# A change to a kernel

A Trainium2 kernel in raw Bass. Each change is traced through the code before it is run; then its result is given, and at the end why.

## The inputs

From the reference program:

~~~python
D_MODEL = 1024
BATCH = 1
SEQ = 256
DEPTH = 2
HEAD_DIM = 64
N_HEADS = 4
MIX_WIDTH = N_HEADS * HEAD_DIM
N_BRANCH = 4
NORM_EPS = 1e-6
MASK_VALUE = -1e30
SB_QBLOCK = 128
RWKV_DECAY_LORA = 64
RWKV_AAA_LORA = 64
RWKV_MV_LORA = 32
RWKV_GATE_LORA = 128
RWKV_GN_EPS = 64e-5
MOBA_BLOCK = 256
MOBA_TOPK = 3
MOBA_QCHUNK = 32
ROPE_THETA = 500000.0
ROPE_DIM = HEAD_DIM // 4
HGRN_CHUNK = 16
D_FF = -(-(8 * D_MODEL) // (3 * 256)) * 256
SB_COLS = 3 * MIX_WIDTH
RWKV_COLS = 3 * MIX_WIDTH + RWKV_DECAY_LORA + RWKV_AAA_LORA + RWKV_GATE_LORA
MOBA_COLS = 3 * MIX_WIDTH
HGRN_COLS = 4 * MIX_WIDTH
SB_OFF = 0
RWKV_OFF = SB_OFF + SB_COLS
MOBA_OFF = RWKV_OFF + RWKV_COLS
HGRN_OFF = MOBA_OFF + MOBA_COLS
GATE_OFF = HGRN_OFF + HGRN_COLS
IN_COLS = GATE_OFF + N_BRANCH * D_MODEL
DEPTH_2 = 1
GRID_W = 64
CTX_LEN = 256
MLA_HEADS = 8
QK_NOPE = 128
QK_ROPE = 64
V_DIM = 128
Q_LORA = 384
KV_LORA = 256
ROPE_BASE = 10000.0
ROPE_PAIRS = QK_ROPE // 4
Q_BLOCK = 128
ML_HEADS = 4
def setup_inputs(seed=0):
    out = dict(first_inputs(seed))
    for name, value in second_inputs(seed + 1).items():
        if name != "x":
            out[name + "_2"] = value
    return out
def setup_inputs(seed=0):
    import zlib
    import numpy as np
    out = dict(_drawn_inputs(seed))
    spreads = {}
    factors = {'rwkv_k_k': 5.491,
     'rwkv_gn_w': 5.96,
     'rwkv_gn_b': 6.034,
     'rwkv_v0': 5.82,
     'hgrn_gn_g': 6.109,
     'final_g': 2.674,
     'ctx_2': 3.308,
     'b_mod_2': 3.99,
     'norm1_2': 8.0,
     'q_norm_2': 8.0,
     'w_uq_2': 3.894,
     'kv_norm_2': 8.0,
     'conv_b_2': 8.0,
     'ml_norm_2': 8.0,
     'ml_skip_2': 8.0,
     'norm2_2': 8.0,
     'final_norm_2': 2.803}
    for name, (base, spread) in spreads.items():
        noise = np.random.default_rng([zlib.crc32(name.encode()), seed]).standard_normal(out[name].shape)
        drawn = base * np.exp(spread * noise) if base else spread * noise
        out[name] = jnp.asarray(drawn.astype(out[name].dtype))
    for name, factor in factors.items():
        out[name] = (out[name] * factor).astype(out[name].dtype)
    return out
~~~

## The kernel

This version passes the check below. Parts that the changes do not touch are left out, as marked.

~~~python
from contextlib import ExitStack
import numpy as np
import concourse.bass as bass
from concourse import mybir
ALU = mybir.AluOpType
ACT = mybir.ActivationFunctionType
F32 = mybir.dt.float32
I32 = mybir.dt.int32
U32 = mybir.dt.uint32
AX = mybir.AxisListType.X
L = 2
DFF = 2816
# ... lines 13 to 24 left out
def constants():
    p = np.arange(128)[:, None]
    f = np.arange(128)[None, :]
    one = lambda c: np.asarray(c, np.float32) * np.ones((128, 128), np.float32)
    parts = {}
    parts["ident"] = one(p == f)
# ... lines 31 to 33 left out
    parts["rmask"] = np.concatenate([lt, le, lt, le], 1)
# ... lines 35 to 53 left out
    ch = np.arange(128) % 64
# ... lines 55 to 103 left out
CST_GROUPS = [["ident", "ones", "misc", "ge", "rmask"],
# ... lines 105 to 121 left out
class Line:
# ... lines 123 to 133 left out
    def wait_ge(self, *names):
        for name in names:
            if name is None or (not self.final and name not in self.table):
                continue
            self.wait_at(*self.table[name])
    def wait_at(self, sem, value):
        if self.seen.get(sem.name, 0) < value:
# ... lines 141 to 188 left out
    def wait_ge(self, sem, value):
        return Counted()
    def matmul(self, *a, **k):
        return Counted()
    def one(self, *a, **k):
        return Counted()
# ... lines 195 to 199 left out
def mix(mixers, fill, plan, rest=True):
    mixers, n = list(mixers), 0
    while mixers or (fill and rest):
        for gx in list(mixers) or [None]:
# ... lines 204 to 206 left out
            for _ in range(plan[min(n, len(plan) - 1)] if mixers else 1):
# ... lines 208 to 212 left out
def build(nc, a, outs, coff, ooff, ocols):
    with ExitStack() as ctx:
# ... lines 215 to 226 left out
        low = ctx.enter_context(nc.sbuf_tensor("low", [128, LOW], F32))
# ... lines 228 to 230 left out
        banks = [ctx.enter_context(nc.psum_tensor(f"ps{i}", [128, 512], F32)) for i in range(8)]
# ... lines 232 to 266 left out
        def c(name, i=None, w=128):
            g, o, n = coff[name]
            if i is None:
                return cst[g][:, o:o + n]
            return cst[g][:, o + i * w:o + (i + 1) * w]
# ... lines 272 to 274 left out
        flat = lambda z: z.rearrange("p a b -> p (a b)")
# ... lines 276 to 306 left out
        ys = [alloc(2, 256) for _ in range(3)]
# ... lines 308 to 330 left out
        mm_ = flat(R.M4)
# ... lines 332 to 348 left out
        R.D = flat(R.rp)[:, 0:1024].rearrange("p (a n) -> p a n", a=8)
        R.DT = flat(R.rp)[:, 1024:2048].rearrange("p (a n) -> p a n", a=8)
        R.X = flat(R.ene).rearrange("p (a n) -> p a n", a=8)
        R.S = alloc(2, 2, 64)
# ... lines 353 to 357 left out
        gx = [B.gates] + [alloc(8, 256) for _ in range(2)]
# ... lines 359 to 372 left out
        M.rq = flat(M.P)[:, 0:1024].rearrange("p (a n) -> p a n", a=4)
# ... lines 374 to 379 left out
        F.buf = [ralloc(2, 2048) for _ in range(3)]
# ... lines 381 to 387 left out
        sc2, gain_x, gain_c, z_col, mod_half = (alloc(8) for _ in range(5))
# ... lines 389 to 400 left out
        T.R, T.rs1, T.qrs, T.krs = T.sgz[:, 3, :], T.sgz[:, 4, :], T.sgz[:, 0, :], flat(T.sgz[:, 1:3, :])
# ... lines 402 to 407 left out
        T.buf = [ralloc_low(2, 2048) for _ in range(3)]
# ... lines 409 to 420 left out
        T.P = [alloc(2, 512) for _ in range(3)]
        T.qr = [T.P[0][:, i, :] for i in range(2)]
        T.kr = T.P[1][:, 0, 0:256]
        T.PT = [alloc(4, 256) for _ in range(3)]
# ... lines 425 to 452 left out
        E.h2t = halves(flat(E.h2))
        E.xs = alloc(8, 128)
        E.sq = flat(E.xs).rearrange("p (a n) -> p a n", a=4)
# ... lines 456 to 467 left out
        crow = flat(cc)
        top16 = flat(E.hid)
# ... lines 470 to 473 left out
        E.SGT = flat(E.bi).rearrange("p (a n) -> p a n", a=4)
        E.hT = flat(E.hid).rearrange("p (a n) -> p a n", a=8)
        E.y = [flat(E.hid) for _ in range(3)] + [flat(E.h2)[:, 0:1024]]
        E.g2b, E.fb = flat(E.SG), flat(E.Sm)
        E.ot = halves(flat(x))
        table, slot_of, bank_of = {}, {}, {}
        ps = lambda name: banks[bank_of.get(name, 0)][:, :]
        wslot = lambda name: slots[slot_of.get(name, 0)]
# ... lines 482 to 526 left out
        def sync_program(S):
            turn = {"n": 0}
            held, landed = {}, {}
            def load(name, *pieces, at=None):
# ... lines 531 to 534 left out
                S.wait_ge(held.get(i))
                for view, src in pieces:
                    S.e.dma_start(view(slots[i]), src).then_inc(s_slot[i], 16)
                    landed[i] = landed.get(i, 0) + 16
# ... lines 539 to 543 left out
            def units(l, c0, w, n):
                columns(f"{l}w{c0}", a["w_in"][l], 8, c0, w)
                for _ in range(n):
# ... lines 547 to 557 left out
                load(f"{l}b{n}", (lambda t: t[:, 0:2048], a["w_branch"][l, n]))
            def none(n):
                for _ in range(n):
                    yield
            S.e.dma_start(col[:, :], a["cols"]).then_inc(s_first, 16)
            S.e.dma_start(flat(x), a["x"]).then_inc(s_first, 16)
            for l in range(L):
                for c0, w in RP_LOADS:
                    columns(f"{l}w{c0}", a["w_in"][l], 8, c0, w)
                    if l == 0 and c0 == RP_LOADS[0][0]:
                        S.e.dma_start(cst0[:, :], a["cst0"]).then_inc(s_cst0, 16)
                if l == 0:
                    S.e.dma_start(early, a["early"]).then_inc(s_par, 16)
                    S.e.dma_start(late, a["late"]).then_inc(s_par, 16)
                    table["par"] = (s_par, 32)
                fill = [proj(l)] + [gate(l, n, ch) for n in (1, 0, 2, 3) for ch in range(2)]
                mix([none(RW_STEPS)], fill, RW_PLAN, False)
                branch(l, 1)
                mix([none(HG_STEPS), none(SB_STEPS), none(MO_STEPS)], fill, MX_PLAN)
                for n in (0, 2, 3):
                    branch(l, n)
                for half in range(2):
                    columns(f"{l}o{half}", a["w_out"][l], 8, 512 * half, 512)
                for m, j in enumerate(FJOBS):
                    if l == 0 and m % 2 and 2 < m < 27:
                        modulation_part((m - 3) // 2)
                    if j[0] == "f" and j[2] == 0:
                        load(fname(l, j), (lambda t: t, a["w_ffn_up"][l, j[1]]))
                    if j[0] == "d" and j[2] == 0:
                        half, kc = j[1]
                        nk = 8 if kc < 2 else 6
                        load(fname(l, j), (lambda t: t[:, 0:nk * 512],
                                           a["w_ffn_down"][l, half, :, 4096 * kc:4096 * kc + 512 * nk]))
            for nm, c0, w, N in IN2:
                for s0 in range(0, w, 512):
                    columns(f"t{nm}{s0}", a["w_in_2"], 8, c0 + s0, min(512, w - s0))
            for ch in range(2):
                columns(f"uq{ch}", a["w_uq_2"], 3, 768 * ch, 768)
            load("qkblk", (lambda t: t[:, 0:2048], a["qk_blocks"]))
            for ch in range(2):
                columns(f"ukv{ch}", a["w_ukv_2"], 2, 1024 * ch, 1024)
            for nm, c0, o in GATES2:
                columns(f"t{nm}{o}", a["w_in_2"], 8, c0 + o, 512)
            columns("to0", a["w_out_2"], 8, 0, 512)
            ring_ = [(turn["n"] + 1 + i) % NSLOT for i in range(NSLOT)]
            order = [5, 6, 7, 8] + ring_[:1] + [3, 4] + [9, 10] + ring_[1:]
            n = 0
            for g_ in range(4):
                for nm in ("gate", "up", "down"):
                    for k in range(8):
                        if n == 0:
                            S.wait_ge("cells.pe", "cells.v", "cells.a")
                        if n == 2:
                            columns("to1", a["w_out_2"], 8, 512, 512)
                        if n == 5:
                            S.wait_ge("yT7", "gates2.pe")
                        load(f"e{g_}{nm}{k}", (lambda t: t, a[f"w_e_{nm}_2"][g_, k]), at=order[n % len(order)])
                        n += 1
            for t in range(2):
                S.wait_ge(f"out{t}.v", f"out{t}.a")
                S.e.dma_start(outs[0, 128 * t:128 * t + 128, :], E.ot[:, t, :]).then_inc(s_out, 16)
            S.e.wait_ge(s_out, 32)
        def tensor_program(PE):
            turn = {"m": 0, "p": 0, "f": 0, "w": 0}
            pool = {"m": [0, 1, 2, 3, 4], "p": [5, 6, 7], "f": list(range(8)), "w": list(range(8))}
            freed = {}
            ident, ones = c("ident"), c("ones")
            def take_bank(i, made, release):
                PE.wait_ge(freed.get(i))
                bank_of[made] = i
                freed[i] = release
                return banks[i]
            def take(kind, made, release):
                which = pool[kind]
                turn[kind] += 1
                return take_bank(which[(turn[kind] - 1) % len(which)], made, release)
            def transposes(lst):
                for o, z in lst:
                    k = z.shape[0]
                    ins = PE.e.transpose(o, z, ident[0:k, 0:k])
# ... lines 638 to 643 stand in the diff
                PE.group(b[:, 0:N], [(ones, sq[:, i, :]) for i in range(n)]).then_inc(*PE(f"{name}.ss"))
            def units(l, nm, c0, w, parts):
                wt = halves(wslot(f"{l}w{c0}")[:, 0:8 * w], 8)
                PE.wait_ge(f"{l}w{c0}")
                o = 0
                for i, kind in enumerate(parts):
                    b = take("p", f"{l}{nm}{i}.ps", f"{l}{nm}{i}.out")
                    if kind == "c":
                        out = b[:, 0:256]
                        prs = [(wt[:, j, o:o + 128], B.h[:, j, :]) for j in range(8)]
                        o += 128
                    else:
                        t = int(kind)
                        out = b[:, 0:256]
                        prs = [(B.h[:, j, 128 * t:128 * t + 128], wt[:, j, o:o + 256]) for j in range(8)]
                        o += 256 if t == 1 else 0
                    PE.group(out, prs[0:4], end=False)
                    yield
                    PE.group(out, prs[4:8], first=False).then_inc(*PE(f"{l}{nm}{i}.ps"))
                    yield
                PE.mark(f"{l}w{c0}.used")
            def proj(l):
                for nm, c0, w, parts in IN1:
                    yield from units(l, nm, c0, w, parts)
            def gate(l, n, ch):
                yield from units(l, f"g{n}{ch}", gate_col(n, ch), 512, "cccc")
            def modulation():
                PE.wait_ge("cc")
                for g3 in range(3):
                    b = take_bank(5, f"mod{g3}.ps", f"mod{g3}.row")
                    for kq in range(4):
                        w = wslot(f"mod{g3}{kq}").rearrange("p (k j n) -> p k j n", k=2, j=4)
                        PE.wait_ge(f"mod{g3}{kq}")
                        for k in range(2):
                            for j in range(4):
                                ins = PE.e.matmul(b[32 * j:32 * j + 2, :], cc[:, 2 * kq + k, :], w[:, k, j, :],
                                                  start=kq == 0 and k == 0, stop=kq == 3 and k == 1)
                        ins.then_inc(*PE(f"mod{g3}{kq}.used"))
                        if kq == 3:
                            PE.mark(f"mod{g3}.ps")
                        yield
                    PE.wait_ge(f"mod{g3}.row")
                    b = take_bank(5, f"mod{g3}.t", f"mod{g3}.out")
                    transposes([(b[:, 128 * i:128 * i + 128], mrow[:, 128 * i:128 * i + 128])
                                for i in range(4)]).then_inc(*PE(f"mod{g3}.t"))
                    yield
            def rwkv(l):
                PE.wait_ge(f"{l}th", f"{l}th1")
                b = take("m", f"{l}lw.ps", f"{l}lw.out")
                for t in range(2):
                    ins = one(b[:, 256 * t:256 * t + 256], R.th[0:65, 128 * t:128 * t + 128], w2r[0:65, l, :])
                ins.then_inc(*PE(f"{l}lw.ps"))
                b = take("m", f"{l}av.ps", f"{l}av.out")
                for i in range(2):
                    ins = one(b[:, 256 * i:256 * i + 256], a2r[64:128, l, 128 * i:128 * i + 128], R.p[64:128, 6, :])
                ins.then_inc(*PE(f"{l}av.ps"))
                yield
                PE.wait_ge(f"{l}sg")
                b = take("m", f"{l}g.ps", f"{l}g")
                for i in range(2):
                    ins = one(b[:, 256 * i:256 * i + 256], g2r[:, l, 128 * i:128 * i + 128], R.sg)
                ins.then_inc(*PE(f"{l}g.ps"))
                yield
                if l:
                    PE.wait_ge(f"{l}p5")
                    b = take("m", f"{l}vv.ps", f"{l}vv")
                    PE.group(b[0:32, 0:256], [(v1r[:, i, :], R.v[:, i, :]) for i in range(2)]).then_inc(
                        *PE(f"{l}vv.ps"))
                    yield
                    PE.wait_ge(f"{l}vv")
                    b = take("m", f"{l}vg.ps", f"{l}vg")
                    for i in range(2):
                        ins = one(b[:, 256 * i:256 * i + 256], v2r[0:32, 128 * i:128 * i + 128], R.vv[0:32, :])
                    ins.then_inc(*PE(f"{l}vg.ps"))
                    yield
                PE.wait_ge(f"{l}kk2")
                b = take("m", f"{l}kn.ps", f"{l}kn")
                one(b[:, :], c("blk"), flat(R.t1)).then_inc(*PE(f"{l}kn.ps"))
                yield
                PE.wait_ge(f"{l}rk")
                b = take("m", f"{l}bo.ps", f"{l}bo")
                one(b[:, :], c("blk"), flat(R.t1)).then_inc(*PE(f"{l}bo.ps"))
# ... lines 726 to 745 left out
                for n, (hd, t) in enumerate(hc):
                    po, i = 64 * (hd % 2), hd // 2
                    b = take("m", f"{l}M{n}.ps", f"{l}M{n}")
                    for z in range(2):
                        ins = one(b[:, 256 * z:256 * z + 256], R.KB[po:po + 64, z, i, 128 * t:128 * t + 128],
                                  flat(R.AR[po:po + 64, i, t, :, :]))
# ... lines 752 to 829 left out
            def stick(l):
# ... lines 831 to 844 left out
                for pr in range(2):
# ... lines 846 to 852 left out
                    for hd in hds:
                        b, lk = bs[hd], K.lk[:, hd, :]
                        PE.e.matmul(b[:, 0:384], ge, lk, start=False, stop=False)
                        PE.e.matmul(b[:, 0:128], ident, c("negsb"), start=False, stop=False)
                        PE.e.matmul(b[:, 256:384], ident, c("negsb"), start=False, stop=False)
# ... lines 858 to 870 left out
            def moba(l):
# ... lines 872 to 879 left out
                for pr in range(2):
# ... lines 881 to 887 left out
                    for hd in hds:
                        PE.e.matmul(bs[hd][:, 0:128], ident, ng, start=False, stop=False)
                        PE.e.matmul(bs[hd][:, 256:384], ident, ng, start=False, stop=True).then_inc(*PE(f"{l}ms{hd}.ps"))
# ... lines 891 to 1011 left out
            for l in range(L):
# ... lines 1013 to 1037 left out
                for _ in range(2):
# ... lines 1039 to 1080 left out
            for m, part in PARTS:
                if m == "S":
                    sums("z1", fin_sq, 1, 256, "w")
                elif m == "M":
                    sums("fin", T.m1sq, 1, 256, "w")
                elif m == "Q":
# ... lines 1087 to 1110 left out
            for j in range(2):
                PE.wait_ge(f"qp{2 * j + 1}0")
                b = take("m", f"qr{j}.ps", f"qr{j}")
                one(b[:, :], c("arot"), flat(T.qpe[:, 2 * j:2 * j + 2, :])).then_inc(*PE(f"qr{j}.ps"))
# ... lines 1115 to 1174 left out
            def stats():
# ... lines 1176 to 1182 left out
                for _ in range(ST_LATE):
# ... lines 1184 to 1205 left out
                for y, nm, read in ((1, "bf", "lg"), (0, "bi", "gr")):
                    b = take_bank(7, f"{nm}.ps", read)
                    for d in range(2):
                        order = [0, 1, 2, 3] if d == 0 else V_ORDER
                        turned = ident if d == 0 else c("flip")
# ... lines 1211 to 1217 left out
                for d in range(2):
# ... lines 1219 to 1222 left out
                    for n, s_ in enumerate(srcs):
                        ins = one(b[:, 4 * n:4 * n + 4], s_, ident[32 * d:32 * d + 4, 32 * d:32 * d + 4])
# ... lines 1225 to 1228 left out
                one(b[:, 0:32], c("flip"), flat(T.XT[:, 1, :, :])).then_inc(*PE("gn.ps"))
# ... lines 1230 to 1241 left out
                one(b[:, 0:256], T.qk[:, i, :], T.xc[:, i, 256:512]).then_inc(*PE(f"tq{i}.ps"))
            for t in range(4):
                for hd in range(0, 4, 2):
                    b = take("m", f"v1{t}{hd}.ps", f"v1{t}{hd}")
                    for i in range(4):
                        PE.wait_ge(f"bd{2 * hd + i}")
                        ins = one(b[:, 128 * i:128 * i + 128],
                                  T.xm[:, 2 * hd + i, t // 2, 2 + 128 * (t % 2):130 + 128 * (t % 2)],
                                  T.BD[:, 2 * hd + i, :])
                    ins.then_inc(*PE(f"v1{t}{hd}.ps"))
            PE.mark("v1.pe")
            def cell(d, q):
                own, AE = 2 * q + d, T.AE[d, q]
                for hd in (q, q + 2):
                    PE.wait_ge("gn", f"tq{2 * hd + 1}", f"tq{2 * hd}")
                    b = take_bank(own, f"mb{d}{hd}.ps", f"mr{d}{hd}")
                    for t in range(2):
                        ins = one(b[:, 128 * t:128 * t + 128], stat(d, "M", t)[:, hd:hd + 1].to_broadcast([128, 128]),
                                  ident)
                    ins.then_inc(*PE(f"mb{d}{hd}.ps"))
                    if d == 0:
                        for s4 in range(0, 4, 2):
                            b_ = take_bank(4 + s4 // 2, f"sc{hd}{s4}.ps", f"sc{hd}{s4}")
                            for z in range(2):
                                ins = PE.group(b_[:, 256 * z:256 * z + 256],
                                               [(T.xc[:, 2 * hd + i, 128 * (s4 + z):128 * (s4 + z) + 128],
                                                 T.qT[:, 2 * hd + i, :]) for i in range(2)])
                            ins.then_inc(*PE(f"sc{hd}{s4}.ps"))
                    yield
                    yield
                    for t in range(2):
                        use = [0, 1] + ([2] if d == 0 and t == 0 else [2, 3] if (d == 0 or t == 0) else [3])
                        PE.wait_ge(f"ae{d}{hd}", "v1.all")
                        b = take_bank(own, f"ch{d}{hd}{t}.ps", f"ch{d}{hd}{t}")
                        PE.group(b[:, 0:257], [(AE[:, s4, 128 * t:128 * t + 128], T.v1[:, s4, hd, :])
                                               for s4 in use]).then_inc(*PE(f"ch{d}{hd}{t}.ps"))
                        yield
            mix([cell(d, q) for d, q in heads], fill, CE_PLAN, False)
            PE.mark("cells.pe")
            mix([iter(range(AHEAD))], fill, [1], False)
            for t in range(2):
                PE.wait_ge(f"hn{t}")
                for hh in range(2):
                    b = take("m", f"yt{t}{hh}.ps", f"yt{t}{hh}")
                    transposes([(b[:, 128 * i:128 * i + 128], T.hn[:, t, 512 * hh + 128 * i:512 * hh + 128 * i + 128])
                                for i in range(4)]).then_inc(*PE(f"yt{t}{hh}.ps"))
            mix([], fill, [1])
            PE.mark("gates2.pe")
            w = halves(wslot("to0")[:, 0:4096], 8)
            PE.wait_ge("to0")
            bs = [take_bank(i, f"tx{i}.ps", f"x2{i}") for i in range(4)]
            for k in range(8):
                PE.wait_ge(f"yT{k}")
                for i in range(4):
                    ins = PE.e.matmul(bs[i][:, 0:256], w[:, k, 128 * i:128 * i + 128], T.yT[:, k, :], start=k == 0,
                                      stop=k == 7)
                    if k == 7:
                        ins.then_inc(*PE(f"tx{i}.ps"))
            PE.mark("to0.used")
            w = halves(wslot("to1")[:, 0:4096], 8)
            PE.wait_ge("to1")
            bl = [take_bank(6 + t, f"lgt{t}.ps", f"logits{t}") for t in range(2)]
            def logits_of(i):
                PE.wait_ge(f"z{i}.x")
                for t in range(2):
                    ins = PE.e.matmul(bl[t][:, 0:16], E.h2[:, i, 128 * t:128 * t + 128], wrt[:, i, :], start=i == 0,
                                      stop=i == 7)
                    if i == 7:
                        ins.then_inc(*PE(f"lgt{t}.ps"))
            for i in range(4):
                b = take_bank(4 + i % 2, f"tx{4 + i}.ps", f"x2{4 + i}")
                PE.group(b[:, 0:256], [(w[:, k, 128 * i:128 * i + 128], T.yT[:, k, :]) for k in range(8)]).then_inc(
                    *PE(f"tx{4 + i}.ps"))
                if i == 3:
                    PE.mark("to1.used")
                logits_of(2 * i)
                logits_of(2 * i + 1)
            pool["m"], pool["p"] = [0, 1, 2, 3, 4], [5, 6, 7]
            b = take_bank(0, "tok.ss", "tok.sqrt")
            PE.wait_ge("sq7.x")
# ... lines 1322 to 1327 stand in the diff
            for hh in range(2):
                for t in range(2):
# ... lines 1330 to 1335 stand in the diff
            PE.wait_ge("bi0")
            one(bx[:, 0:128], ones[0:16, :], E.bi[0:16, 0, 0:128]).then_inc(*PE("bx0.ps"))
            PE.wait_ge("h211")
            def first_tokens(i):
                PE.wait_ge("Sm0")
                b = take_bank((2, 3, 6, 7)[i % 4], f"xs0{i}.ps", f"xs0{i}")
                gathered(b[:, 0:128], i, 0, 128).then_inc(*PE(f"xs0{i}.ps"))
            first_tokens(0)
            first_tokens(1)
            def slots_of_tokens():
                PE.wait_ge("bi1")
                one(bx[:, 128:512], ones[0:16, :], E.bi[0:16, 0, 128:512]).then_inc(*PE("bx.ps"))
                PE.wait_ge("bi2")
                one(by[:, :], ones[0:16, :], E.bi[0:16, 1, :]).then_inc(*PE("by.ps"))
            def tokens_of(g_, h):
                PE.wait_ge("Sm1")
                b = take_bank(h, f"xg{g_}{h}.ps", f"xg{g_}{h}")
                for i in range(4):
                    ins = gathered(b[:, 128 * i:128 * i + 128], 4 * h + i, 128 * g_, 128 * g_ + 128)
                ins.then_inc(*PE(f"xg{g_}{h}.ps"))
            def turned_weights(t):
                PE.wait_ge("SG")
                b = take_bank(4 + t, f"sgt{t}.ps", f"sgt{t}")
                transposes([(b[:, 128 * g_:128 * g_ + 128], E.SG[:, t, 128 * g_:128 * g_ + 128])
                            for g_ in range(4)]).then_inc(*PE(f"sgt{t}.ps"))
            def residual(t, hh):
                for i in range(4):
                    PE.e.matmul(banks[4 + 2 * t + hh][:, 128 * i:128 * i + 128], x[:, 4 * hh + i, 128 * t:128 * t + 128],
                                ident, start=False, stop=False)
            def row(name, bank, hh, column):
                b = take_bank(bank, f"{name}{hh}.ps", f"{name}{hh}")
                for i in range(4):
                    ins = one(b[:, 128 * i:128 * i + 128], column(4 * hh + i).to_broadcast([128, 128]), ident)
                ins.then_inc(*PE(f"{name}{hh}.ps"))
            between = {(0, "gate", i): (lambda i=i: first_tokens(i + 2)) for i in range(6)}
            between[0, "gate", 6] = slots_of_tokens
            for z in range(2):
                between[0, "up", 4 + z] = lambda z=z: turned_weights(z)
                between[0, "up", 6 + z] = lambda z=z: row("g2b", 6 + z, z, lambda i: mod[:, 40 + i, 0:1])
                for g_ in range(3):
                    between[g_, "down", z] = lambda g_=g_, z=z: tokens_of(g_ + 1, z)
                between[3, "down", z] = lambda z=z: row("fb", z, z, lambda i: pc("final_norm_2", i))
                for t in range(2):
                    between[1, "gate", 1 + 2 * t + z] = lambda t=t, z=z: residual(t, z)
            def stream(g_, nm, lhs, bs):
                for k in range(8):
                    w = wslot(f"e{g_}{nm}{k}").rearrange("p (e n) -> p e n", e=4)
                    PE.wait_ge(f"e{g_}{nm}{k}", f"xs0{k}" if (g_, nm) == (0, "gate") else None)
                    for ch in range(2):
                        for e_ in range(4):
                            ins = PE.e.matmul(bs[ch][32 * e_:32 * e_ + 32, :], lhs(k, e_),
                                              w[:, e_, 512 * ch:512 * ch + 512], start=k == 0, stop=k == 7)
                    ins.then_inc(*PE(f"e{g_}{nm}{k}.used"))
                    if (g_, nm, k) in between:
                        between[g_, nm, k]()
                    if g_ and nm == "gate" and k == 0:
                        combine(g_ - 1)
            def last_down(bs):
                for ch in range(2):
                    for n in range(4):
                        ld = f"e3down{4 * ch + n}"
                        w = wslot(ld).rearrange("p (k e n) -> p k e n", k=2, e=4)
                        PE.wait_ge(ld)
                        for z in range(2):
                            k = 2 * n + z
                            for e_ in range(4):
                                ins = PE.e.matmul(bs[ch][32 * e_:32 * e_ + 32, :], E.hT[:, k, 32 * e_:32 * e_ + 32],
                                                  w[:, z, e_, :], start=k == 0, stop=k == 7)
                        ins.then_inc(*PE(f"{ld}.used"))
                        if (3, "down", 4 * ch + n) in between:
# ... lines 1406 to 1411 stand in the diff
                    for t in range(2):
                        PE.wait_ge(f"y{g_}{ch}", "sgt0", "sgt1")
                        if g_ == 0:
                            take_bank(4 + 2 * t + ch, f"acc{t}{ch}.ps", f"os{t}{ch}")
                        ins = PE.e.matmul(banks[4 + 2 * t + ch][:, :], E.SGT[:, g_, 128 * t:128 * t + 128],
                                          E.y[g_][:, 512 * ch:512 * ch + 512], start=g_ == 0, stop=g_ == 3)
                        if g_ == 3:
                            ins.then_inc(*PE(f"acc{t}{ch}"))
            for g_ in range(4):
                mine = lambda k, e_: E.xs[:, k, 32 * e_:32 * e_ + 32]
                if g_:
                    PE.wait_ge(f"xg{g_}1")
                bs = [take_bank(ch, f"eg{g_}{ch}.ps", f"eg{g_}{ch}") for ch in range(2)]
                stream(g_, "gate", mine, bs)
                bs = [take_bank(2 + ch, f"eu{g_}{ch}.ps", f"eu{g_}{ch}") for ch in range(2)]
                stream(g_, "up", mine, bs)
                PE.wait_ge(f"eu{g_}1")
                for ch in range(2):
                    b = take_bank(ch, f"et{g_}{ch}.ps", f"et{g_}{ch}")
                    transposes([(b[:, 128 * i:128 * i + 128], E.hid[:, ch, 128 * i:128 * i + 128])
                                for i in range(4)]).then_inc(*PE(f"et{g_}{ch}.ps"))
                PE.wait_ge(f"et{g_}1")
                bs = [take_bank(2 + ch, f"ed{g_}{ch}.ps", f"y{g_}{ch}") for ch in range(2)]
                if g_ < 3:
                    stream(g_, "down", lambda k, e_: E.hT[:, k, 32 * e_:32 * e_ + 32], bs)
                else:
                    last_down(bs)
        def scalar_program(A):
            Exp, Ln, Copy, Tanh = ACT.Exp, ACT.Ln, ACT.Copy, ACT.Tanh
            def take_copy(out, z):
                return A.act(out, z, Copy)
            def squares(name, sq, src, D):
                A.act(sq, src, ACT.Square, scale=float(D) ** -0.5).then_inc(*A(f"{name}.sq"))
            def inverse_root(name, rs, eps=misc(1)):
                A.wait_ge(f"{name}.ss")
                A.act(rs, ps(f"{name}.ss")[:, 0:rs.shape[1]], Ln, bias=eps).then_inc(*A(f"{name}.ln"))
                A.act(rs, rs, Exp, scale=-0.5).then_inc(*A(f"{name}.rs"))
            def evict(l, nm, i, out, f=Copy, scale=1.0, bias=None, name=None):
                A.wait_ge(f"{l}{nm}{i}.ps")
                A.act(out, ps(f"{l}{nm}{i}.ps")[:, 0:256], f, scale=scale, bias=bias).then_inc(
                    *A(name or f"{l}{nm}{i}.out"))
            def input_unit(l, nm, i):
                if nm == "hq":
                    if i < 2:
                        evict(l, nm, i, B.hq[:, i, :])
                    else:
                        evict(l, nm, i, B.hf[:, i - 2, :], Exp, scale=-1.0)
                if nm == "hg":
                    if i < 2:
                        evict(l, nm, i, B.hi[:, i, :])
                    else:
                        evict(l, nm, i, B.hg[:, i - 2, :], Tanh, scale=0.5, name=f"{l}{nm}{i}.th")
                if nm == "sq":
                    evict(l, nm, i, B.sqk[:, i, :], scale=0.125 if i < 2 else 1.0)
                if nm == "sv":
                    evict(l, nm, i, B.sv[:, i, :])
                if nm == "mq":
                    evict(l, nm, i, B.mqk[:, i, :], scale=0.125 if i < 2 else 1.0)
                if nm == "mv":
                    evict(l, nm, i, B.mv[:, i, :])
            def late(n, done):
                for i in range(n):
                    yield
                    if i:
                        done(i - 1)
                    yield
                done(n - 1)
            def proj(l):
                for nm, c0, w, parts in IN1:
                    yield from late(len(parts), lambda i, nm=nm: input_unit(l, nm, i))
            def gate(l, n, ch):
                buf = B.mg if n == 1 else gx[max(n - 1, 0)]
                yield from late(4, lambda i: evict(l, f"g{n}{ch}", i, buf[:, 4 * ch + i, :], Tanh, scale=0.5))
            def none(n):
                for _ in range(n):
                    yield
            def modulation():
                for g3 in range(3):
                    yield from none(3)
                    A.wait_ge(f"mod{g3}.ps", "mrow")
# ... lines 1492 to 1615 left out
            def ffn(l):
                mods = modulation()
                for m in range(len(FJOBS)):
                    if m + 2 < len(FJOBS):
                        split(l, m + 2)
                    elif l == 1:
# ... lines 1622 to 1635 left out
            for l in range(L):
# ... lines 1637 to 1652 left out
                if l == 1:
                    A.e.dma_start(flat(T.ctxT), a["ctx"]).then_inc(s_ctx, 16)
# ... lines 1655 to 1860 left out
            for ch in range(2):
                for t in range(2):
                    A.wait_ge(f"acc{t}{ch}")
                    A.act(flat(E.xs)[:, 512 * ch:512 * ch + 512], banks[4 + 2 * t + ch][:, :], ACT.Square,
# ... lines 1865 to 1870 left out
        def vector_program(V):
# ... lines 1872 to 1890 left out
            def none(n):
                for _ in range(n):
# ... lines 1893 to 1912 left out
            def by_head(z):
                return flat(z).rearrange("p (g d) -> p g d", d=64)
# ... lines 1915 to 1926 left out
            def rwkv(l):
# ... lines 1928 to 1973 left out
                for n in range(8):
                    V.wait_ge(f"{l}M{n}.ps")
                    V.tt(R.M4[:, n, :], ps(f"{l}M{n}.ps")[:, :], c("rmask"), mul).then_inc(*V(f"{l}M{n}"))
# ... lines 1977 to 1983 left out
                V.tt(R.D, R.D, bc8(c("ident")), add).then_inc(*V())
                V.tt(R.DT, R.M4[:, :, 0:128], bc8(c("levt", 0)), mul).then_inc(*V())
                V.tt(R.DT, R.DT, bc8(c("ident")), add).then_inc(*V(f"{l}D00", f"{l}D01"))
# ... lines 1987 to 2022 left out
                variances(f"{l}y", R.y, True, halves(flat(R.Lm[:, 0:4, :])), R.st)
# ... lines 2024 to 2078 left out
            def hgrn(l):
                idb = c("ident").unsqueeze(1).to_broadcast([128, 4, 128])
# ... lines 2081 to 2096 left out
                for lev in range(1, 8):
                    m = 1 << (lev - 1)
                    part = lambda z, half: flat(z).rearrange("p (b k m) -> p b k m", k=2, m=m)[:, :, half, :]
# ... lines 2100 to 2187 left out
            def ffn(l):
# ... lines 2189 to 2208 left out
                for m, j in enumerate(FJOBS):
# ... lines 2210 to 2213 left out
                    elif l == 1:
# ... lines 2215 to 2450 left out
            def cell(d, q):
                AE, dn = T.AE[d, q], T.dn[d, q]
                for hd in (q, q + 2):
# ... lines 2454 to 2456 left out
                    mk = c("rmask", 1) if d == 0 else c("ge")
# ... lines 2458 to 2554 left out
            for g_ in range(4):
# ... lines 2556 to 2561 left out
                for ch in range(2):
# ... lines 2563 to 2565 left out
                    if g_ == 3:
                        V.wait_ge("fb1")
                        o = slice(512 * ch, 512 * ch + 512)
                        for t in range(2):
# ... lines 2570 to 2572 left out
                            V.tt(E.ot[:, t, o], banks[4 + 2 * t + ch][:, :], E.fb[:, o], mul).then_inc(*V())
# ... lines 2574 to 2578 left out
            V.stt(E.ot[:, 1, 512:1024], banks[7][:, :], E.sr[:, 1, 0:1], E.fb[:, 512:1024], mul, mul).then_inc(*V("out1.v"))
# ... lines 2580 to 2612 left out
        def _(e):
            start("sp", e, s_out, sync_program)
        @block.scalar
        def _(e):
            start("a", e, s_a, scalar_program)
        @block.vector
        def _(e):
            start("v", e, s_v, vector_program)
        @block.gpsimd
        def _(e):
            start("g", e, s_g, pool_program)
        @block.tensor
        def _(e):
# ... lines 2626 to 2735 left out
~~~

## The check

Each version is built for the chip and then run in the instruction-level simulator with its race detector on. The run must end, and the outputs must be finite and agree with the reference within bounds. A version can fail by a data race, a semaphore race, a deadlock, NaN or inf, wrong values, a read of memory that it has not written, or a refusal by the build. The simulator fills memory that was never written with NaN and refuses most reads of bytes that still belong to an earlier tile.

## Change 1, to the kernel above

~~~diff
--- before.py
+++ after.py
@@ -638,6 +638,10 @@
                 return ins
             def one(out, l, r):
                 return PE.e.matmul(out, l, r, start=True, stop=True)
+            def keep_busy(i, n):
+                PE.wait_ge(freed.get(i))
+                for _ in range(n):
+                    one(banks[i][:, 0:256], ident, c("rmask")[:, 0:256])
             def sums(name, sq, n, N, kind="m"):
                 PE.wait_ge(f"{name}.fold" if n == 1 else f"{name}.sq")
                 b = take(kind, f"{name}.ss", f"{name}.ln")
@@ -1322,6 +1326,7 @@
             for t in range(2):
                 ins = one(b[:, t:t + 1], E.sq[:, 0, 128 * t:128 * t + 128], ones[:, 0:1])
             ins.then_inc(*PE("tok.ss"))
+            keep_busy(5, 5)
             PE.wait_ge("aff")
             b = take_bank(7, "at.ps", "at")
             transposes([(b[0:16, 128 * t:128 * t + 128], E.aff[:, t, :]) for t in range(2)]).then_inc(*PE("at.ps"))
@@ -1330,6 +1335,7 @@
                     b = take_bank(2 * t + hh, f"h2{t}{hh}.ps", f"h2{t}{hh}")
                     transposes([(b[:, 128 * i:128 * i + 128], E.h2[:, 4 * hh + i, 128 * t:128 * t + 128])
                                 for i in range(4)]).then_inc(*PE(f"h2{t}{hh}.ps"))
+            keep_busy(5, 6)
             def gathered(out, i, lo, hi_):
                 return PE.group(out, [(E.h2t[:, t, 128 * i:128 * i + 128], E.Sm[:, t, lo:hi_]) for t in range(2)])
             bx, by = take_bank(4, "bx.ps", "Sm1"), take_bank(5, "by.ps", "SG")
@@ -1406,6 +1412,8 @@
                             between[3, "down", 4 * ch + n]()
                         if ch and n == 1:
                             combine(3, (0,))
+                        elif 3 <= 4 * ch + n < 7:
+                            keep_busy(0, 4)
                 combine(3, (1,))
             def combine(g_, halves_=(0, 1)):
                 for ch in halves_:
~~~

### Trace

1. The diff, hunk by hunk.
 - `keep_busy(i, n)`: waits on `freed.get(i)`, then issues n matmuls of `ident` against `c("rmask")[:, 0:256]` into columns 0:256 of bank i. No increment, no change to `freed` or `bank_of`.
 - After `tok.ss`: `keep_busy(5, 5)`.
 - After the four `h2{t}{hh}` transposes: `keep_busy(5, 6)`.
 - In `last_down`: `keep_busy(0, 4)` where `3 <= 4 * ch + n < 7` and the combine branch is not taken.

2. Operands. `ident` is 128 x 128 F32 in SBUF. `rmask` is `np.concatenate([lt, le, lt, le], 1)`, 512 columns, so 0:256 lies inside it. The output is 128 x 256 F32, 1024 bytes of a 2048-byte bank. The Trainium skill's PSUM page allows one matmul up to one bank of fp32, so the shape is legal. `one` is defined just above and `freed` in the enclosing function. In the counting pass `matmul` returns `Counted()`, so no attribute is missing.

3. Who writes `rmask`, and is it alive so late? `CST_GROUPS` puts it in the first group with `ident` and `ones`; `cst0` is loaded under `s_cst0` at the start. `cell` reads `c("rmask", 1)`, after nearly everything else, and `row` still uses `ident` in group 3. Printed loads after that go to slots through `at=`. The line placing slots 5 to 10 is left out, but no printed line writes the mask again.

4. First call. Which name does bank 5 hold? The loop `take_bank(4 + i % 2, f"tx{4 + i}.ps", f"x2{4 + i}")` runs i=0 bank 4, i=1 bank 5 (`x25`), i=2 bank 4, i=3 bank 5 (`x27`). Then `tok.ss` takes bank 0. So the call waits on `x27`, the release of `tx7`. The logits sit in banks 6 and 7. Could `x27` wait on something PE issues later? `logits_of(7)` already made PE wait for `z7.x`, and `sq7.x` was waited for too; `tx7.ps` itself is already issued. The five writes follow the declared last reader of bank 5.

5. Second call. Between the calls PE takes bank 7 for `at` and banks 0, 1, 2, 3 for `h2`. `freed[5]` remains `x27`, so the second wait adds nothing new. Next comes `take_bank(5, "by.ps", "SG")`, whose data is written by `one(by[:, :], ...)` with start=True over all 512 columns. Could a dummy write land over `by`? The dummies precede it on PE, and the skill's TensorE page says matmuls start and complete in program order. No reader of `by` is released before `by.ps`, so the filler is never seen.

6. Third call, trips by hand. Index 0: `between[3, "down", 0]` runs `row("fb", 0, 0, ...)`, setting `freed[0] = "fb0"`. Index 1: `fb1` in bank 1. Index 2: nothing. Index 3 (ch=0, n=3): filler. Index 4 (ch=1, n=0): filler. Index 5 (ch=1, n=1): `combine(3, (0,))`, so the `elif` is skipped. Index 6: filler. Index 7: none, then `combine(3, (1,))`.

7. Does filler damage open accumulation? The down groups are in banks 2 and 3 (`take_bank(2 + ch, f"ed{g_}{ch}.ps", ...)`), with k=0..7 across trips; bank 3's group is open at indices 4 and 6. The output sums live in banks 4 to 7, open since group 0. A start=True write clears bits only in its own 2 KiB bank, so bank 0 touches neither.

8. Does bank 0 have a pending reader? `eg30` was followed by `et30` and then `fb0`, each through `take_bank`. The filler waits for `fb0`, which is the registered release. The printed epilogue reads `banks[4 + 2 * t + ch]` and `banks[7]`, never bank 0.

9. Can waiting on `fb0` at index 3 close a cycle? `fb0.ps` is incremented at index 0, and `e3down3.used` is attached before the filler. The evicting line is left out. Printed: V has `V.wait_ge("fb1")` before forming `E.ot`, whose input needs the later combine. An eviction held behind `e3down3.used` would still be satisfied. Nothing printed puts it behind a later PE event.

10. Semaphore counts. The filler carries no `then_inc`, so every `PE(name)` value and each `mark` stays as before; `.used` is still attached to the real matmul ahead of it. Slot releases to SP are unchanged.

11. Weighing. The call 1 and 2 waits are for the same `x27` as the later `by` take. The riskiest access is the bank 0 filler inside the last down projection; it is closed by `PE.wait_ge(freed.get(i))` resolving to `fb0`. What remains is the unprinted position of that eviction and the unprinted placement of late slots. The forecast is a pass, with extra PE time only.

Verdict before the run: it passes the check (chance of passing: 91 in 100).

### Result

The version passed the check. It also gave the right result on a Trainium2 chip.

## Why change 1 passed

A near version failed with a data race:

~~~text
RaceCondition: Single-core race (core 0)
READ(low) without proper synchronization with prior op WRITE(low) which is DVE instruction #1205, but this READ is only synchronized with DVE instructions through #1204.
Prior Instruction I-5395 : DVE TensorTensor wait:S[s_v_results]>=1204 out=[dt.float32@low_set:[[15456, 128], [1, 512]]] in=[dt.float32@ps4_set:[[512, 128], [1, 512]], dt.float32@high_set+1024:[[27776, 128], [1, 512]]] op=AluOpType.mult  update:S[s_v_results]++1
[cut]
~~~

From that version to this one:

~~~diff
--- before.py
+++ after.py
@@ -642,5 +642,5 @@
                 PE.wait_ge(freed.get(i))
                 for _ in range(n):
-                    one(banks[i][:, 0:256], ident, flat(x)[:, 0:256])
+                    one(banks[i][:, 0:256], ident, c("rmask")[:, 0:256])
             def sums(name, sq, n, N, kind="m"):
                 PE.wait_ge(f"{name}.fold" if n == 1 else f"{name}.sq")
~~~

The easiest place to break is the operand that the filler matmuls read late in `last_down`. `combine(3, (0,))` runs at index 5, and its sums let DVE start the epilogue: `V.tt(E.ot[:, t, o], banks[4 + 2 * t + ch][:, :], E.fb[:, o], mul)`. `E.ot = halves(flat(x))`, so that store lands in `x`. PE then runs `keep_busy(0, 4)` at index 6, waiting only on `freed.get(0)`, which is `fb0`.

The near version streamed `flat(x)[:, 0:256]`. Its message names a TensorTensor mult from `ps4` into 512 columns of `low`, with the reader synchronized only through DVE #1204 and the write being #1205. That fits t=0, ch=0, whose destination covers those 256 columns. The reading instruction is cut off, so the index 6 filler is the likely one.

This version reads `c("rmask")[:, 0:256]`, a constant grouped with `ident`. No printed line writes it after its load, so no new DVE order is needed. The rule comes from the message: a read must be synchronized with the prior write.

The destination is safe too. Bank 0's last take is `fb0`, the open down group is in bank 3, and the output sums are in banks 4 to 7. The PSUM page limits what a starting matmul clears to its own bank and written quadrants.

The trace in hindsight. The forecast was right. Step 3 decided it by asking who writes `rmask` and whether it survives; steps 6 to 8 correctly close bank 0. The trace did not note that `E.ot` overlays `x`, and step 11 ranked the bank 0 destination as riskiest, while the near run failed on the source operand.

Step 3 is false in saying `cell` reads the mask "after nearly everything else": the two output projections, the routing and all four expert groups follow the cells. That read therefore does not show the mask alive at index 6. Step 3 also says that the printed loads after that go to slots through `at=`, but `columns("to1", a["w_out_2"], 8, 512, 512)`, issued after the wait on the cells, passes no `at=`.

Step 3 also rested on the unprinted placement of late slots, and step 9 on the unprinted `fb0` eviction. The pass settles both for the simulator, and the correct chip result agrees.

To carry over. When filler matmuls are added whose results are discarded, check the source operand's buffer for overlays and late writers as carefully as the PSUM bank, since the filler carries only the waits it is given.
